# A change to a kernel

A Trainium2 kernel in raw Bass. Each change is traced through the code before it is run; then its result is given, and at the end why.

## The inputs

From the reference program:

~~~python
D_MODEL = 1024
BATCH = 1
SEQ = 512
DEPTH = 2
DEC_BATCH = 8
DEC_SEQ = 8
PAST_LEN = 512
PAGE_SIZE = 128
N_HEADS = 16
HEAD_DIM = D_MODEL // N_HEADS
N_A_LAYERS = DEPTH // 2
N_B_LAYERS = DEPTH - N_A_LAYERS
CONV_A_WIDTH = 31
FFN_CONV_WIDTH = 3
D_FF = ((8 * D_MODEL // 3 + 255) // 256) * 256
Q_BLOCK = 128
EPS = 1e-6
SB_BIAS_INIT = -7.0
kernel_name = 'yoco_conformer_stickbreak_decoder_step'
_drawn_inputs = setup_inputs
def setup_inputs(seed: int = 0) -> dict:
    key = jax.random.key(seed)
    ks = iter(jax.random.split(key, 40))
    def nrm(shape, scale):
        return jax.random.normal(next(ks), shape, jnp.float32) * scale
    def gain(shape):
        return 1.0 + nrm(shape, 0.05)
    n_pages = PAST_LEN // PAGE_SIZE
    n_used = DEC_BATCH * n_pages
    n_phys = n_used + n_used // 4
    page_table = jax.random.permutation(next(ks), n_phys)[:n_used].reshape(DEC_BATCH, n_pages).astype(jnp.int32)
    hd = N_HEADS * HEAD_DIM
    return {
        'x_prompt': nrm((BATCH, SEQ, D_MODEL), 1.0),
        'x_sample': nrm((DEC_BATCH, DEC_SEQ, D_MODEL), 1.0),
        'c_prompt': nrm((BATCH, D_MODEL), 1.0),
        'c_sample': nrm((DEC_BATCH, D_MODEL), 1.0),
        'state_conv_a': nrm((N_A_LAYERS, DEC_BATCH, CONV_A_WIDTH - 1, D_MODEL), 0.5),
        'state_ffn_conv': nrm((DEPTH, DEC_BATCH, FFN_CONV_WIDTH - 1, D_FF), 1.0),
        'cache_k': nrm((n_phys, PAGE_SIZE, N_HEADS, HEAD_DIM), 1.0),
        'cache_v': nrm((n_phys, PAGE_SIZE, N_HEADS, HEAD_DIM), 1.0),
        'page_table': page_table,
        'w_ada': nrm((DEPTH, D_MODEL, 6 * D_MODEL), D_MODEL ** -0.5),
        'b_ada': nrm((DEPTH, 6 * D_MODEL), 0.02),
        'g_pre_mix': gain((DEPTH, D_MODEL)),
        'g_post_mix': gain((DEPTH, D_MODEL)),
        'g_pre_ffn': gain((DEPTH, D_MODEL)),
        'g_post_ffn': gain((DEPTH, D_MODEL)),
        'w_a_in': nrm((N_A_LAYERS, D_MODEL, 2 * D_MODEL), D_MODEL ** -0.5),
        'w_a_dw': nrm((N_A_LAYERS, CONV_A_WIDTH, D_MODEL), CONV_A_WIDTH ** -0.5),
        'b_a_dw': nrm((N_A_LAYERS, D_MODEL), 0.02),
        'ln_a_g': gain((N_A_LAYERS, D_MODEL)),
        'ln_a_b': nrm((N_A_LAYERS, D_MODEL), 0.02),
        'w_a_out': nrm((N_A_LAYERS, D_MODEL, D_MODEL), D_MODEL ** -0.5),
        'g_kv': gain((D_MODEL,)),
        'w_kv': nrm((D_MODEL, 2 * hd), D_MODEL ** -0.5),
        'w_q': nrm((N_B_LAYERS, D_MODEL, hd), 0.5 * D_MODEL ** -0.5),
        'w_o': nrm((N_B_LAYERS, hd, D_MODEL), hd ** -0.5),
        'b_sb': SB_BIAS_INIT + nrm((N_B_LAYERS, N_HEADS), 0.1),
        'w_ffn_up': nrm((DEPTH, D_MODEL, 2 * D_FF), D_MODEL ** -0.5),
        'w_ffn_dw': nrm((DEPTH, FFN_CONV_WIDTH, D_FF), FFN_CONV_WIDTH ** -0.5),
        'b_ffn_dw': nrm((DEPTH, D_FF), 0.02),
        'w_ffn_down': nrm((DEPTH, D_FF, D_MODEL), D_FF ** -0.5),
    }
def setup_inputs(seed=0):
    import zlib
    import numpy as np
    out = dict(_drawn_inputs(seed))
    spreads = {}
    factors = {'ln_a_b': 3.499, 'b_ffn_dw': 5.696}
    for name, (base, spread) in spreads.items():
        noise = np.random.default_rng([zlib.crc32(name.encode()), seed]).standard_normal(out[name].shape)
        drawn = base * np.exp(spread * noise) if base else spread * noise
        out[name] = __import__('jax').numpy.asarray(drawn.astype(out[name].dtype))
    for name, factor in factors.items():
        out[name] = (out[name] * factor).astype(out[name].dtype)
    return out
~~~

## The kernel

This version passes the check below. Parts that the changes do not touch are left out, as marked.

~~~python
from collections import namedtuple
from contextlib import ExitStack
import numpy as np
import concourse.bass as bass
from concourse import mybir
F32 = mybir.dt.float32
F32R = mybir.dt.float32r
BF16 = mybir.dt.bfloat16
I32 = mybir.dt.int32
ALU = mybir.AluOpType
ACT = mybir.ActivationFunctionType
P = 128
D = 1024
C = D // P
TP = 512
NS, TS = 8, 8
TT = TP + NS * TS
HALF = TT // 2
HP = TP - HALF
NB = 1 + NS
DEPTH = 2
# ... lines 22 to 26 left out
WA = 31
# ... lines 28 to 31 left out
MODS = 6 * C
# ... lines 33 to 38 left out
for _name, _n in (("g_pre_mix", 2 * C), ("g_post_mix", 2 * C), ("g_pre_ffn", 2 * C), ("g_post_ffn", 2 * C),
                  ("b_a_dw", C), ("ln_a_g", C), ("ln_a_b", C), ("g_kv", C), ("w_a_dw", C * WA),
# ... lines 41 to 44 left out
ADA_TILES = 4
GROUP = ADA_TILES * 4
GROUPS = DEPTH * MODS // GROUP
PIECES = 2 * C
ADA_RING = 4
QUARTERS = 4
FIRST_CHUNKS = [q + C // 2 * j for q in range(QUARTERS) for j in range(2)]
HN = 3
CONSTS = 21
# ... lines 54 to 60 stand in the diff
DIAGS = [sum(PE_TAPS[:i + 1]) for i in range(C)]
BEFORE_BLOCK = [0] * 2 + [4] * 12 + [0] * 2
# ... lines 63 to 69 stand in the diff
def _blocks_in_order():
    out = [Block("a_in", 0, u, None, 0, C, u, u) for u in range(2 * C)]
    def halves(phase, row, order):
        for h in range(2):
            for pos, n in enumerate(order[h]):
# ... lines 75 to 104 left out
    load, first, slot, prior = [], [], [], []
    held, used = [None] * RING, [-RING + n for n in range(RING)]
    at = {}
# ... lines 108 to 115 left out
        elif not kept and key not in held:
# ... lines 117 to 200 left out
        for out, at in ((made, k), (rounded, k - 1), (low, k - 2)):
# ... lines 202 to 214 left out
def half_cols(h):
    return h * HALF, (h + 1) * HALF
def prompt_cols(h):
    return h * HALF, min((h + 1) * HALF, TP)
def trunk_kernel(nc, x_in, c_in, par_in, b_sb_in, w_ada, w_k8, w_down, state_a, state_f,
                 cache_kt, cache_v, page_table, y_out, conv_a_p, conv_a_s, ffn_tails, k_out, v_out):
    with ExitStack() as ctx:
        cursor = [16512]
        def place(name, shape, dtype=F32, at=None):
            size = int(np.prod(shape[1:])) * (2 if dtype == BF16 else 4)
            size = (size + 31) // 32 * 32
            here = cursor[0] if at is None else at[0]
            if at is None:
                cursor[0] += size
            else:
                at[0] += size
                assert at[0] <= at[1], (name, at)
            return nc.alloc_sbuf_tensor_at(name, shape, dtype, offset=here)
# ... lines 233 to 244 left out
        h_off = cursor[0]
# ... lines 246 to 255 left out
        mean_w = place("mean_w", [P, P])
# ... lines 257 to 267 left out
        tri_at = [y_off, y_off + C * TT * 4]
        tri_f = place("tri_f", [P, P], at=tri_at)
        neg_ones_f = place("neg_ones_f", [P, P], at=tri_at)
        q_t = place("q_t", [P, PAIRS, TT], at=[y_off, y_off + C * TT * 4])
        wide = region(2 * FC * HALF * 4)
        at = wide()
# ... lines 274 to 278 left out
        u_p = place("u_p", [P, C, WA - 1 + TP], at=(at := wide()))
        u_s = place("u_s", [P, C, NS, WA - 1 + TS], at=at)
        diag = [place(f"diag{s}", [P, DIAG_TILE, P], at=at) for s in range(2)]
        ada_w = [place(f"ada_w{s}", [P, C * P], at=at) for s in range(ADA_RING)]
        first_at, last_at = wide(), [y_off + 2 * P * 4 * 2, y_off + C * TT * 4]
        ada_first = ada_w + [place(f"ada_u{j}", [P, C * P], at=first_at) for j in range(6)]
        ada_first += [place(f"ada_y{j}", [P, C * P], at=last_at) for j in range(4)]
        ada_first += [place(f"ada_s{j}", [P, C * P], at=[o, o + C * P * 4])
# ... lines 287 to 292 stand in the diff
        att_new = place("att_new", [P, PAIRS, NS * TS], at=at)
        att_from = at[0]
        temp = region(229368 // 32 * 32 - cursor[0])
        at = temp()
# ... lines 297 to 302 left out
        shared = at[0] - temp()[0]
        s_prod = place("s_prod", [P, NS, TS, WA], at=temp())
        h_first = place("h_first", [P, 2, TP], at=temp())
        c_raw = place("c_raw", [P, C, NB], at=temp())
        sq = place("sq", [P, 2, TT], at=temp(4 * HALF * 4))
        sig = place("sig", [P, TT], at=(at := temp(shared)))
# ... lines 309 to 315 stand in the diff
        x_sq_spare = place("x_sq_spare", [P, 2, HALF], at=list(at))
        cv = place("cv", [P, HALF], at=at)
        val = place("val", [P, HALF], at=at)
# ... lines 319 to 322 left out
        at = [att_from, temp()[1]]
# ... lines 324 to 337 left out
        at = behind_raw(0)
# ... lines 339 to 345 left out
        v_page = [place(f"v_page{t}", [P, D], at=ring_at(w_off, n))
                  for t, n in enumerate((s_one, s_two, RING + s_one, RING + s_two))]
        ps = ctx.enter_context(nc.psum_tensor("ps", [P, 8, 512], F32))
        def slot(s):
# ... lines 350 to 356 stand in the diff
            return ap.rearrange("p (s t) -> p s t", s=NS)
        def seq_all(tile):
            return tile[:, :, TP:TT].rearrange("p c (s t) -> p c s t", s=NS)
        def by_seq(ap):
            return ap.unsqueeze(3).to_broadcast([P, C, NS, TS])
# ... lines 362 to 367 left out
        pair_free = [sem(f"bank_pair_free{s}") for s in range(2)]
        bank_free = [sem(f"bank_free{s}") for s in range(8)]
        ada_in = [sem(f"ada_in{s}") for s in range(ADA_RING)]
        ada_first_in = [sem(f"ada_first_in{n}") for n in range(PIECES)]
        first_sq, first_acc, first_seq, seq_made = (
            sem(n) for n in ("first_x_squared", "first_x_sq_added", "first_seq_step", "seq_products_made"))
        first_copied, first_turned, first_ready, first_coef = (
            sem(f"first_{n}") for n in ("rows_copied", "rows_transposed", "mod_ready", "coefficients"))
        c_ready, ada_done, mod_ready, coef_ready = (
            sem(n) for n in ("c_silu", "ada_piece_done", "mod_ready", "coefficients"))
        mod_copied, mod_turned = sem("mod_rows_copied"), sem("mod_transposed")
        diag_made, taps_pe = sem("tap_diagonals_made"), sem("pe_taps_added")
        sq_ready, sq_used, a_stat, a_rs = (sem(n) for n in ("sq_ready", "sq_summed", "ln_sum_done", "ln_scales"))
# ... lines 381 to 387 left out
        taps, conv_seq, conv_centred, pads_ready = (
            sem(n) for n in ("taps_added", "seq_taps_added", "conv_centred", "pads_zeroed"))
# ... lines 390 to 429 left out
        def _(sp):
            sp.dma_start(x[:], x_in).then_inc(s_x, 16)
            def ada_piece(n):
                if n < PIECES:
                    sp.dma_start(ada_first[n][:], w_ada[n]).then_inc(ada_first_in[n], 16)
                    return
                if n in OWN_TILE or n in OWN_AGAIN:
# ... lines 437 to 446 stand in the diff
                sp.dma_start(ada_w[r % ADA_RING][:], w_ada[n]).then_inc(ada_in[r % ADA_RING], 16)
            def weights(n):
                bl = BLOCKS[LOAD_FIRST[n]]
                src = w_down if bl.phase == "down" else w_k8
                if n >= RING:
                    sp.wait_ge(s_lo, n - RING + 1)
                sp.dma_start(raw[n % RING][:, 0:bl.k * P], src[bl.row]).then_inc(w_in[n % RING], 16)
            for n in range(PIECES):
# ... lines 455 to 459 left out
            piece = PIECES
            for b in range(2 * C):
                for _ in range(BEFORE_BLOCK[b]):
# ... lines 463 to 473 left out
            sp.wait_ge(s_pages, 16)
            sp.wait_ge(s_lo, O_LOAD + 1)
            sp.wait_ge(buffers_free, 1)
            for t in range(PAGES):
                page_load(sp, 0, t, k_page, cache_kt, k_in)
            for i in range(1, NS):
                sp.wait_ge(k_used, i)
                for t in range(PAGES):
                    page_load(sp, i, t, k_page, cache_kt, k_in)
            sp.wait_ge(k_used, NS)
            for n in range(O_LOAD + 2, LOADS):
                weights(n)
            for c in (N_CHAINS - 2, N_CHAINS - 1):
                lo, hi = half_cols(CHAINS[c].half)
                for p in range(C // 2):
                    sp.wait_ge(x_ready, c * (C // 2) + p + 1)
                    sp.dma_start(y_out[:, 2 * p:2 * p + 2, lo:hi], x[:, 2 * p:2 * p + 2, lo:hi]).then_inc(x_stored, 16)
            sp.wait_ge(x_stored, 16 * C)
        @block.tensor
        def _(pe):
            flat = ps[:].rearrange("p b c -> p (b c)")
            def bank_wait(b):
                for kind, k, count in FREE[b]:
                    pe.wait_ge((pair_free if kind == "pair" else bank_free)[k], count)
            def norm_wait(norm, kb, h):
                pe.wait_ge(h_ready, STEP[norm, kb, h] + 1)
# ... lines 500 to 533 left out
            def stat_matmuls(src, start, stop):
                for b in range(2):
                    mm = pe.matmul(ps[:, 2 * STAT + b, 0:HALF], lhsT=mean_w[:], rhs=src[:, b * HALF:(b + 1) * HALF],
                                   start=start, stop=stop)
                return mm
            def x_stat(c):
                bank = ps[:, 2 * STAT + CHAINS[c].half, 0:HALF]
                pe.wait_ge(x_acc, (C // 2) * (c + 1))
                pe.matmul(bank, lhsT=mean_w[:], rhs=x_sum[:, 0, :], start=True, stop=True).then_inc(stat_done, 1)
            def chain_stats(b):
                for c, ch in enumerate(CHAINS):
                    bank = ps[:, 2 * STAT + ch.half, 0:HALF]
                    if b - ch.ended == min(ch.y_stat, len(BLOCKS) - 1 - ch.ended):
                        pe.wait_ge(y_acc, (C - 1) * (c + 1))
                        pe.matmul(bank, lhsT=mean_w[:], rhs=y_sum[ch.half][:], start=True, stop=True)\
# ... lines 549 to 551 left out
            def ada_piece(n):
                kb, h = n % PIECES // 2, n % 2
                if n in OWN_TILE or n in OWN_AGAIN:
# ... lines 555 to 577 stand in the diff
            def conv_taps(i):
                pe.wait_ge(pair_free[1], i + 1)
                pe.wait_ge(diag_made, DIAGS[i])
                if i >= 2:
                    pe.wait_ge(taps, TAP_DONE[i - 2])
                for k in range(PE_TAPS[i]):
                    d = diag[i % 2][:, k, :] if k < DIAG_TILE else diag_more[:, k - DIAG_TILE, :]
                    mm = pe.matmul(ps[:, 4 + i % 2, :], lhsT=d, rhs=u_p[:, i, k:k + TP],
                                   start=(k == 0), stop=(k == PE_TAPS[i] - 1))
                mm.then_inc(taps_pe, 1)
            def first_pieces(q):
                if q >= 2:
                    pe.wait_ge(*quarter(first_copied, mod_copied, q - 2))
                for kb in range(C):
                    n, k = 4 * q + kb // 2, kb % 2
                    if k == 0:
                        pe.wait_ge(ada_first_in[n], 16)
# ... lines 595 to 598 left out
                    if k:
                        mm.then_inc(ada_done, 1)
            def first_turn(q):
                pe.wait_ge(*quarter(first_copied, mod_copied, q))
                if q >= 2:
                    pe.wait_ge(*quarter(first_ready, mod_ready, q - 2))
# ... lines 605 to 611 left out
            stat_matmuls(x_first, True, True).then_inc(a_stat, 1)
# ... lines 613 to 616 left out
            for n, kb in enumerate(FIRST_CHUNKS):
                pe.wait_ge(h_ready, (STEP[0, kb, None] if n % 2 else STEP[0, kb, 1]) + 1)
                both_halves(0, kbs=(kb,))
                both_halves(1, kbs=(kb,))
# ... lines 621 to 623 left out
            def before_block(b):
                for n in range(sum(BEFORE_BLOCK[:b]), sum(BEFORE_BLOCK[:b + 1])):
                    ada_piece(PIECES + n)
            for b in range(2, 2 * C):
# ... lines 628 to 630 left out
                else:
                    both_halves(b, range(C // 2))
                    if PE_TAPS[b // 2 - 1]:
                        conv_taps(b // 2 - 1)
# ... lines 635 to 648 stand in the diff
            def late_pieces(count):
                nonlocal piece
                for n in range(piece, piece + count):
                    ada_piece(n)
# ... lines 653 to 659 stand in the diff
                mm.then_inc(sq_used, 1)
            late_pieces(ADA_RING)
# ... lines 662 to 672 stand in the diff
                ready = None
                if bl.phase in ("a_out", "k", "q") and bl.pos == 0:
                    ready = lambda kb: norm_wait(NORM_OF[bl.phase], kb, bl.half)
                elif bl.phase == "up" and bl.pos == 0:
                    ready = lambda kb: norm_wait(5 if bl.layer else 2, kb, bl.half)
                elif bl.phase == "down" and bl.pos == 0:
                    ready = lambda kb: pe.wait_ge(act_ready, (2 * bl.layer + bl.half) * FC + bl.part * FH + kb + 1)
                one_half(b, ready)
                chain_stats(b)
            for kb in range(C):
# ... lines 683 to 691 stand in the diff
                for kb in range(C):
                    norm_wait(5 if bl.layer else 2, kb, bl.half)
                    one_half(b, kbs=(kb,))
                    one_half(b + 1, kbs=(kb,))
                chain_stats(b)
                chain_stats(b + 1)
            for b in range(2 * C + RING, V0):
# ... lines 699 to 702 left out
                if b == 2 * C + 3:
                    turn_group(GROUPS - 2)
                elif b == 2 * C + 6:
                    turn_group(GROUPS - 1)
                next_block(b)
            def v_block(n, tiles):
                b = V0 + n
                pe.wait_ge(s_lo, LOAD[b] + 1)
                for j in range(2):
                    kb = 2 * (n % 4) + j
                    if n < 4 and 4 in tiles:
                        norm_wait(3, kb, 1)
# ... lines 715 to 921 left out
        def _(act):
# ... lines 923 to 926 left out
            act.activation(c_act[:, :, 0:NB], c_raw[:], ACT.Silu).then_inc(c_ready, 1)
            def split(n):
                s, cols = n % RING, BLOCKS[LOAD_FIRST[n]].k * P
                act.wait_ge(w_in[s], 16 * (n // RING) + 16)
                if RING <= SLOT[n] < C:
                    if BLOCKS[LOAD_FIRST[n]].phase == "a_out":
                        act.wait_ge(conv_stored, 32)
                        if SLOT[n] == C - 1:
                            act.wait_ge(ada_done, PIECES * GROUPS)
# ... lines 936 to 939 left out
                act.activation(w_hi[SLOT[n]][:, 0:cols], raw[s][:, 0:cols], ACT.Copy).then_inc(s_hi, 1)
# ... lines 941 to 944 left out
            def h_step(norm, n, h):
                o = STEP[norm, n, h]
                act.wait_ge(hn_made, o + 1)
                if norm == 0 and h:
                    act.activation(pair_of(h_hi, n)[:, :, TP:TT], pair_of(hn_s, n), ACT.Copy).then_inc(h_hi_ready, 1)
# ... lines 950 to 956 left out
                if n is None:
                    act.activation(h_hi[:, :, TP:TT], hn_s[:], ACT.Copy).then_inc(h_hi_ready, 1)
                    return
                lo, hi = half_cols(h) if norm == 3 else prompt_cols(h)
                if norm == 3:
                    act.activation(h_hi[:, n, lo:hi], hn[o % HN][:, 0:hi - lo], ACT.Copy).then_inc(h_hi_ready, 1)
# ... lines 963 to 971 left out
            def silu_hi(n, h):
                o = STEP[1, n, h]
                act.wait_ge(silu_made, h * C + n + 1)
                lo, hi = half_cols(h)
                act.activation(h_hi[:, n, lo:hi], hn[o % HN][:], ACT.Copy).then_inc(h_hi_ready, 1)
            act.wait_ge(s_const, CONSTS)
            act.wait_ge(s_x, 16)
            for n in range(C):
                if n >= 3:
                    act.wait_ge(first_acc, n - 2)
                act.activation(sq[:, n % 2, :] if n else x_first[:], x[:, n, :], ACT.Square).then_inc(first_sq, 1)
# ... lines 983 to 989 stand in the diff
                    .then_inc(quarter(first_copied, mod_copied, q)[0], 1)
            act.preload_act_table_set(LN_EXP)
            first_copy(0)
            split(0)
            split(1)
            act.wait_ge(a_stat, 1)
            act.activation(two(rs[:]), slot(STAT), ACT.Ln, bias=eps_col[:, 0:1]).then_inc(a_ln, 1)
            act.wait_ge(a_ln, 1)
            act.activation(rs[:], rs[:], ACT.Exp, scale=-0.5).then_inc(a_rs, 1)
# ... lines 999 to 1006 left out
            def seq_products(i, taps_of):
                if taps_of.start == 0:
                    act.wait_ge(pair_free[1], i + 1)
                    if i:
                        act.wait_ge(conv_seq, i)
                for k in taps_of:
                    out, src, w = s_prod[:, :, :, k], u_s[:, i, :, k:k + TS], prm("w_a_dw", i * WA + k)
# ... lines 1014 to 1020 left out
            for i in range(C):
                act.wait_ge(gemm_done, 2 * i + 1)
                if i > 0:
                    act.wait_ge(pair_free[1], i)
                act.activation(two(sig[:]), slot(0), ACT.Sigmoid).then_inc(pair_free[0], 1)
# ... lines 1026 to 1030 left out
                for k in range(min(PE_TAPS[i], DIAG_TILE)):
                    act.activation(diag[i % 2][:, k, :], ident[:], ACT.Copy, scale=prm("w_a_dw", i * WA + k))\
# ... lines 1033 to 1037 left out
                if i == C - 1:
                    act.wait_ge(gemm_done, 2 * C)
                    for k in range(DIAG_TILE, PE_TAPS[i]):
                        act.activation(diag_more[:, k - DIAG_TILE, :], ident[:], ACT.Copy,
                                       scale=prm("w_a_dw", i * WA + k)).then_inc(diag_made, 1)
                if i:
                    seq_products(i - 1, range(ahead, WA))
            seq_products(C - 1, range(0, WA))
            def ln_square(h, p):
                q = h * (C // 2) + p
                lo, hi = half_cols(h)
# ... lines 1049 to 1055 stand in the diff
                    act.preload_act_table_set(LN_EXP)
                act.wait_ge(sq_used, (h + 1) * (C // 2))
                act.activation(rs[:, lo:hi], ps[:, 2 * STAT + h, 0:HALF], ACT.Ln, bias=eps_col[:, 0:1]).then_inc(a_ln, 1)
                act.wait_ge(a_ln, 2 + h)
                act.activation(rs[:, lo:hi], rs[:, lo:hi], ACT.Exp, scale=-0.5).then_inc(a_rs, 1)
            def ln_silu(n, h):
                if n < C:
                    silu_step(n, h)
# ... lines 1064 to 1083 stand in the diff
                lo, hi = half_cols(h)
                act.preload_act_table_set(LN_EXP)
                act.wait_ge(stat_done, e + 1)
                act.activation(rs[:, lo:hi], ps[:, 2 * STAT + h, 0:HALF], ACT.Ln, bias=eps_col[:, 0:1]).then_inc(ln_done, 1)
                act.wait_ge(ln_done, e + 1)
                act.activation(rs[:, lo:hi], rs[:, lo:hi], ACT.Exp, scale=-0.5).then_inc(rs_ready, 1)
            def square_pair(c, p):
                lo, hi = half_cols(CHAINS[c].half)
# ... lines 1092 to 1095 left out
                act.activation((x_sq_spare if spare else x_sq if p else x_sum)[:], x[:, 2 * p:2 * p + 2, lo:hi], ACT.Square).then_inc(xsq_ready, 1)
            def chain_steps(b):
                for c, ch in enumerate(CHAINS):
# ... lines 1099 to 1113 left out
            def drain_y(b):
# ... lines 1115 to 1123 left out
                act.activation(y_sq[pos % 2][:] if pos else y_sum[bl.half][:], bank, ACT.Square).then_inc(ysq_ready, 1)
# ... lines 1125 to 1144 left out
            def drain_value(b):
# ... lines 1146 to 1149 left out
                act.activation(val[:], ps[:, BANK[b], 0:HALF], ACT.Copy).then_inc(bank_free[BANK[b]], 1)
                act.wait_ge(conv_done, g + 1)
                act.activation(ge[:], cv[:], ACT.Gelu_apprx_tanh).then_inc(gelu_done, 1)
            def gated_hi(b):
# ... lines 1154 to 1161 left out
                act.activation(act_hi[:, bl.unit // 2, :], prod[:], ACT.Copy).then_inc(act_hi_done, 1)
            def after_block(b):
# ... lines 1164 to 1170 left out
                elif bl.phase == "k":
                    lo, hi = half_cols(bl.half)
                    act.wait_ge(gemm_done, b + 1)
                    act.activation(k_t[:, bl.unit, lo:hi], ps[:, BANK[b], 0:HALF], ACT.Copy).then_inc(bank_free[BANK[b]], 1)
# ... lines 1175 to 1204 left out
            def softplus_hi(j, i):
# ... lines 1206 to 1208 left out
                act.activation(sp_hi[j][:], att[j][:], ACT.Copy).then_inc(sp_hi_done, 1)
# ... lines 1210 to 1282 left out
        def _(dve):
            def split(n):
                s, cols = SLOT[n], BLOCKS[LOAD_FIRST[n]].k * P
                dve.wait_ge(s_hi, n + 1)
                dve.tensor_tensor(w_lo[s][:, 0:cols], raw[n % RING][:, 0:cols], w_hi[s][:, 0:cols].bitcast(F32),
                                  ALU.subtract).then_inc(s_lo, 1)
# ... lines 1289 to 1292 left out
            def gain_of(name, l):
                return par[:, PAR[name] + l * C:PAR[name] + (l + 1) * C].unsqueeze(2).to_broadcast([P, C, NB])
# ... lines 1295 to 1299 left out
                    .then_inc(coef_ready, 1)
            def bias_mod(g):
                b = par[:, PAR["b_ada"] + g * GROUP:PAR["b_ada"] + (g + 1) * GROUP].rearrange("p (t q) -> p t q", q=4)\
# ... lines 1303 to 1309 stand in the diff
            def norm_make(norm, n, h):
                o = STEP[norm, n, h]
                if norm in COEF:
                    a, count = a_mod[COEF[norm][0]], COEF[norm][1]
                    dve.wait_ge(coef_ready, count)
                if n is None:
# ... lines 1316 to 1318 left out
                    dve.tensor_tensor(hn_s[:], x[:, :, TP:TT], rs[:, TP:TT].unsqueeze(1).to_broadcast([P, C, TT - TP]),
                                      ALU.mult).then_inc(hn_seq, 1)
                    dve.wait_ge(hn_seq, k + 1)
                    dve.tensor_tensor(t, t, by_seq(a[:, :, 1:NB]), ALU.mult).then_inc(hn_seq, 1)
                    dve.wait_ge(hn_seq, k + 2)
                    dve.tensor_tensor(t, t, by_seq(mod[:, layer, at:at + C, 1:NB]), ALU.add).then_inc(hn_made, 1)
                    return
                lo, hi = half_cols(h) if norm in (1, 3) else prompt_cols(h)
                out = hn[o % HN][:, 0:hi - lo]
# ... lines 1328 to 1334 stand in the diff
                    dve.scalar_tensor_tensor(out=out, in0=x[:, n, lo:hi], scalar=scalar, in1=rs[:, lo:hi],
                                             op0=ALU.mult, op1=ALU.mult).then_inc(hn_made, 1)
            def norm_low(norm, n, h):
                o = STEP[norm, n, h]
                dve.wait_ge(h_hi_ready, o + 1)
                if n is None:
                    dve.tensor_tensor(h_lo[:, :, TP:TT], hn_s[:], h_hi[:, :, TP:TT].bitcast(F32), ALU.subtract)\
                        .then_inc(h_ready, 1)
                    return
                lo, hi = half_cols(h) if norm in (1, 3) else prompt_cols(h)
                out, high, src = h_lo[:, n, lo:hi], h_hi[:, n, lo:hi].bitcast(F32), hn[o % HN][:, 0:hi - lo]
                if norm in (1, 3):
                    dve.tensor_tensor(out, src, high, ALU.subtract).then_inc(h_ready, 1)
                else:
                    layer, at = SHIFT[norm]
                    dve.scalar_tensor_tensor(out=out, in0=src, scalar=mod[:, layer, at + n, 0:1], in1=high,
                                             op0=ALU.add, op1=ALU.subtract).then_inc(h_ready, 1)
            dve.wait_ge(s_x, 16)
            for n in range(1, C):
# ... lines 1354 to 1356 left out
                dve.tensor_tensor(x_first[:], x_first[:], sq[:, n % 2, :], ALU.add).then_inc(first_acc, 1)
# ... lines 1358 to 1360 left out
            def first_mod(q):
                b = pair_of(par[:, PAR["b_ada"]:PAR["b_ada"] + C], q), pair_of(par[:, PAR["b_ada"] + C:PAR["b_ada"] + 2 * C], q)
                src = ps[:, 2 * STAT + q % 2, 0:ADA_TILES * NB].rearrange("p (t b) -> p t b", b=NB)
# ... lines 1364 to 1366 left out
                dve.tensor_tensor(scale, src[:, 2:4], b[1].unsqueeze(2).to_broadcast([P, 2, NB]), ALU.add)\
                    .then_inc(quarter(first_ready, mod_ready, q)[0], 1)
                dve.wait_ge(*quarter(first_ready, mod_ready, q))
# ... lines 1370 to 1379 left out
            def first_seq_make(q):
# ... lines 1381 to 1384 left out
                dve.tensor_tensor(t, t, each(pair_of(a_mod[0], q)[:, :, 1:NB]), ALU.mult).then_inc(first_seq, 1)
                dve.wait_ge(first_seq, 2 + q)
                dve.tensor_tensor(t, t, each(pair_of(mod[:, 0, 0:C], q)[:, :, 1:NB]), ALU.add).then_inc(hn_made, 1)
# ... lines 1388 to 1392 left out
            def first_seq_low(q):
                dve.wait_ge(h_hi_ready, STEP[0, q, 1] + 1)
                dve.tensor_tensor(pair_of(h_lo, q)[:, :, TP:TT], pair_of(hn_s, q), pair_of(h_hi, q)[:, :, TP:TT].bitcast(F32),
                                  ALU.subtract).then_inc(h_ready, 1)
            for q in range(QUARTERS):
                first_mod(q)
                if q == 0:
                    dve.wait_ge(a_rs, 1)
# ... lines 1401 to 1410 left out
            def tap(i, n):
# ... lines 1412 to 1418 left out
                last = n - 1 if n <= turn and not odd else n - 2
# ... lines 1420 to 1422 left out
                else:
                    dve.wait_ge(taps, g + max(last, 0) + 1)
# ... lines 1425 to 1436 left out
            def early_taps(i, part):
                if part.start == 0:
                    dve.wait_ge(pair_free[1], i + 1)
# ... lines 1440 to 1444 left out
            def seq_conv(i):
                dve.wait_ge(seq_made, i + 1)
                dve.tensor_reduce(out=seq(y[:, i, TP:TT]), in_=s_prod[:], axis=mybir.AxisListType.X, op=ALU.add)\
                    .then_inc(conv_seq, 1)
            def glu(i):
                dve.wait_ge(pair_free[0], i + 1)
# ... lines 1451 to 1456 left out
                ins.then_inc(pair_free[1], 1)
# ... lines 1458 to 1462 left out
            for i in range(1, C):
                early, made = EARLY_TAPS[i - 1], WA - PE_TAPS[i - 1] + 1
# ... lines 1465 to 1473 left out
                if i < C - 1:
                    split_ahead(2 * i + 1)
                late_taps(i - 1, range(early + late, made))
# ... lines 1477 to 1502 stand in the diff
                m, n = y_number(bl)[1], bl.pos
                if n:
                    dve.wait_ge(ysq_ready, m * C + n + 1)
# ... lines 1506 to 1508 left out
            def scale_pair(c, p):
                ch = CHAINS[c]
                lo, hi = half_cols(ch.half)
                t = y[:, 2 * p:2 * p + 2, lo:hi]
                if p == 0 and ch.half:
                    wait_drained(dve, ch.ended)
                    dve.wait_ge(coef_ready, 2 * ch.r + 2)
                    dve.tensor_tensor(seq_all(y), seq_all(y), by_seq(g_mod[ch.r % 2][:, :, 1:NB]), ALU.mult)\
# ... lines 1517 to 1519 left out
                dve.tensor_tensor(t, t, rs[:, lo:hi].unsqueeze(1).to_broadcast([P, 2, HALF]), ALU.mult).then_inc(y_normed, 1)
# ... lines 1521 to 1534 left out
            def chain_steps(b):
# ... lines 1536 to 1552 left out
                made, _, low = spread_steps(b)
# ... lines 1554 to 1590 left out
            def after_block(b):
# ... lines 1592 to 1613 left out
                if b == V0:
                    dve.wait_ge(mod_ready, GROUPS)
# ... lines 1616 to 1635 left out
            def softplus_lo(j, i):
                dve.wait_ge(sp_hi_done, 2 * i + (j + 1))
                dve.tensor_tensor(sp_lo[j][:], att[j][:], sp_hi[j][:].bitcast(F32), ALU.subtract).then_inc(sp_lo_done, 1)
# ... lines 1639 to 1641 left out
            def seq_o(i):
                dve.wait_ge(seq_o_turned, i + 1)
                for lo in range(2):
                    if lo:
                        dve.wait_ge(seq_hi_done, i + 1)
                    for j in range(2):
                        r = slice(HD * j, HD * j + HD)
                        src = ps[r, 7, 256:384].rearrange("p (a t h q) -> p t a h q", a=2, h=2, q=TS)[:, :, :, j]
# ... lines 1650 to 1724 left out
        def _(pool):
            pool.memset(c_act[:], 0.0).then_inc(pads_ready, 1)
# ... lines 1727 to 1729 left out
            pool.memset(mean_w[:], 1.0 / D).then_inc(s_const, 1)
# ... lines 1731 to 1744 left out
            pool.affine_select(out=four_diag[:], in_=four_diag[:], compare_op=ALU.is_equal, fill=0.0, base=0,
                               pattern=[[-32, ADA_TILES], [-1, NB]], channel_multiplier=1).then_inc(s_const, 1)
# ... lines 1747 to 1764 left out
            pool.wait_ge(ada_done, PIECES)
            pool.dma_start(u_s[:], state_a).then_inc(s_state, 16)
            pool.memset(u_p[:, :, 0:WA - 1], 0.0).then_inc(pads_ready, 1)
            pool.wait_ge(pair_free[1], C)
            pool.dma_start(conv_a_p, u_p[:, :, TP:TP + WA - 1]).then_inc(conv_stored, 16)
# ... lines 1770 to 1804 left out
            pool.wait_ge(mod_ready, GROUPS)
# ... lines 1806 to 1812 left out
            pool.dma_start(v_out[TP:TT], v_n[0:TT - TP, 4, :]).then_inc(kv_stored, 16)
# ... lines 1814 to 1832 left out
            def stage_new(dst, src, i):
                for j in range(2):
                    r = slice(HD * j, HD * j + HD)
                    pool.tensor_copy(dst[r, :, j, :], src[r, :, i * TS:(i + 1) * TS]).then_inc(new_staged, 1)
# ... lines 1837 to 1870 left out
def kernel(**inputs):
# ... lines 1872 to 1897 left out
    w_ada = v["w_ada"].reshape(DEPTH, C, P, GROUPS // DEPTH, 2, C * P).transpose(0, 3, 1, 4, 2, 5).reshape(-1, P, C * P)
# ... lines 1899 to 1932 left out
~~~

## The check

Each version is built for the chip and then run in the instruction-level simulator with its race detector on. The run must end, and the outputs must be finite and agree with the reference within bounds. A version can fail by a data race, a semaphore race, a deadlock, NaN or inf, wrong values, a read of memory that it has not written, or a refusal by the build. The simulator fills memory that was never written with NaN and refuses most reads of bytes that still belong to an earlier tile.

## Change 1, to the kernel above

~~~diff
--- before.py
+++ after.py
@@ -54,7 +54,7 @@
 RING = 3
 PE_TAPS = [0] + [6] * (C - 3) + [7, 16]
 DIAG_TILE = 7
-EARLY_TAPS = [WA - PE_TAPS[0] + 1] + [18] * (C - 3) + [6, 0]
+EARLY_TAPS = [22] + [18] * (C - 3) + [6, 0]
 TURNS_FROM = [1] * (C - 1) + [3]
 TAP_DONE = [sum(WA - n + 1 for n in PE_TAPS[:i + 1]) for i in range(C)]
 PE_SUMS = [sum(n > 0 for n in PE_TAPS[:i + 1]) for i in range(C)]
@@ -63,7 +63,8 @@
 GROUP_END = {5: 1, 9: 2, 13: 3}
 LATE_PIECES = PIECES * 4
 OWN_TILE = range(LATE_PIECES + ADA_RING, LATE_PIECES + ADA_RING + 7)
-OWN_AGAIN = range(OWN_TILE.stop + ADA_RING, OWN_TILE.stop + ADA_RING + 5)
+AGAIN_AT = ((4608, 3), (9216, 4), (13312, 5), (23040, 7), (27648, 7), (32768, 7))
+OWN_AGAIN = range(OWN_TILE.stop + ADA_RING, OWN_TILE.stop + ADA_RING + 6)
 RING_PIECES = [n for n in range(PIECES, PIECES * GROUPS) if n not in OWN_TILE and n not in OWN_AGAIN]
 RING_AT = {n: r for r, n in enumerate(RING_PIECES)}
 Block = namedtuple("Block", "phase layer unit half part k row pos")
@@ -287,6 +288,8 @@
                       for j, o in enumerate((w_off + 2 * FH * P * 4, w_off + 5 * FH * P * 4))]
         ada_own = [place(f"ada_h{j}", [P, C * P], at=[h_off + j * C * P * 4, h_off + (j + 1) * C * P * 4])
                    for j in range(len(OWN_TILE))]
+        ada_again = [place(f"ada_g{j}", [P, C * P], at=[h_off + o, h_off + o + C * P * 4])
+                     for j, (o, _) in enumerate(AGAIN_AT)]
         diag_more = place("diag_more", [P, PE_TAPS[-1] - DIAG_TILE, P], at=[h_off + 7 * C * P * 4, h_off + 9 * C * P * 4])
         k_t = place("k_t", [P, PAIRS, TT], at=(at := wide()))
         v_n = place("v_n", [P, 5, D], at=at)
@@ -309,7 +312,7 @@
         odd_taps = place("odd_taps", [P, TP], at=at)
         mod_t = place("mod_t", [P, 4 * P], at=at)
         c_act = place("c_act", [P, C, 32], at=at)
-        mu = place("mu", [P, TT], at=temp(shared))
+        sq_ln = [place("sq_ln0", [P, TT], at=temp(shared)), place("sq_ln1", [P, TT], at=at)]
         x_first = place("x_first", [P, TT], at=temp(shared))
         g_pad = [place(f"g_pad{j}", [P, WF - 1 + HALF], at=(at if j else (at := temp(shared)))) for j in range(2)]
         g_seq = [place(f"g_seq{j}", [P, NS, WF - 1 + TS], at=at) for j in range(2)]
@@ -350,7 +353,7 @@
             return ps[:, 2 * s:2 * s + 2, 0:HALF]
         def two(ap):
             return ap.rearrange("p (b t) -> p b t", b=2)
-        STAT = 2
+        STAT, MEAN_BANK = 2, (0, 3)
         def prm(name, index, count=1):
             return par[:, PAR[name] + index:PAR[name] + index + count]
         def seq(ap):
@@ -437,10 +440,10 @@
                     again = n in OWN_AGAIN
                     j = n - (OWN_AGAIN if again else OWN_TILE).start
                     if again:
-                        sp.wait_ge(ada_done, OWN_TILE.start + j + 1)
+                        sp.wait_ge(ada_done, OWN_TILE.start + AGAIN_AT[j][1])
                     else:
                         sp.wait_ge(gemm_done, 2 * C)
-                    sp.dma_start(ada_own[j][:], w_ada[n]).then_inc(ada_first_in[ADA_RING + j], 16)
+                    sp.dma_start((ada_again if again else ada_own)[j][:], w_ada[n]).then_inc(ada_first_in[ADA_RING + j], 16)
                     return
                 r = RING_AT[n]
                 sp.wait_ge(ada_done, (RING_PIECES[r - ADA_RING] if r >= ADA_RING else r) + 1)
@@ -555,23 +558,27 @@
                     again = n in OWN_AGAIN
                     j = n - (OWN_AGAIN if again else OWN_TILE).start
                     pe.wait_ge(ada_first_in[ADA_RING + j], 48 if again else 32)
-                    w = ada_own[j]
+                    w = (ada_again if again else ada_own)[j]
                 else:
                     r = RING_AT[n]
                     pe.wait_ge(ada_in[r % ADA_RING], 16 * (r // ADA_RING + 1))
                     w = ada_w[r % ADA_RING]
-                if n % PIECES == 0:
+                last = n // PIECES == GROUPS - 1
+                if n % PIECES == 0 and last:
+                    pe.wait_ge(mod_ready, GROUPS - 2)
+                elif n % PIECES == 0:
                     pe.wait_ge(mod_copied, n // PIECES)
                 for j in range(2):
                     t = 2 * h + j
-                    mm = pe.matmul(ps[32 * t:32 * t + 32, 6, :], lhsT=c_act[:, kb, :], rhs=w[:, j * 512:(j + 1) * 512],
+                    mm = pe.matmul(ps[32 * t:32 * t + 32, 7 if last else 6, :], lhsT=c_act[:, kb, :], rhs=w[:, j * 512:(j + 1) * 512],
                                    start=(kb == 0), stop=(kb == C - 1), skip_group_check=True)
                 mm.then_inc(ada_done, 1)
             def turn_group(g):
                 pe.wait_ge(mod_copied, g + 1)
                 pe.wait_ge(mod_ready, g)
                 for q in range(4):
-                    mm = pe.matmul(ps[:, 7, q * ADA_TILES * NB:(q + 1) * ADA_TILES * NB], lhsT=mod_t[:, q * P:(q + 1) * P],
+                    mm = pe.matmul(ps[:, 6 if g >= GROUPS - 2 else 7, q * ADA_TILES * NB:(q + 1) * ADA_TILES * NB],
+                                   lhsT=mod_t[:, q * P:(q + 1) * P],
                                    rhs=four_diag[:].rearrange("p a b -> p (a b)"), start=(q == 0), stop=True,
                                    skip_group_check=True)
                 mm.then_inc(mod_turned, 1)
@@ -635,14 +642,14 @@
                     both_halves(b, range(C // 2, C))
                 if b in GROUP_END:
                     turn_group(GROUP_END[b])
-            def mean_sum(n):
+            def mean_sum(n, h):
                 if n == 0:
-                    pe.wait_ge(pair_free[0], C)
+                    pe.wait_ge(pair_free[h], C)
                 pe.wait_ge(taps, TAP_DONE[n])
-                pe.wait_ge(conv_seq, n + 1)
-                for h in range(2):
-                    mm = pe.matmul(ps[:, h, 0:HALF], lhsT=mean_w[:], rhs=y[:, n, h * HALF:(h + 1) * HALF],
-                                   start=(n == 0), stop=(n == C - 1))
+                if h:
+                    pe.wait_ge(conv_seq, n + 1)
+                mm = pe.matmul(ps[:, MEAN_BANK[h], 0:HALF], lhsT=mean_w[:], rhs=y[:, n, h * HALF:(h + 1) * HALF],
+                               start=(n == 0), stop=(n == C - 1))
                 if n == C - 1:
                     mm.then_inc(a_stat, 1)
             piece = LATE_PIECES
@@ -653,7 +660,7 @@
                 piece += count
             def square_sum(h, p):
                 pe.wait_ge(sq_ready, h * (C // 2) + p + 1)
-                pair = two(sq[:, p % 2, :])
+                pair = two(sq_ln[p % 2][:])
                 for j in range(2):
                     mm = pe.matmul(ps[:, 2 * STAT + h, 0:HALF], lhsT=mean_w[:], rhs=pair[:, j, :],
                                    start=(p + j == 0), stop=(p == C // 2 - 1 and j == 1))
@@ -662,11 +669,13 @@
             conv_taps(C - 1)
             late_pieces(len(OWN_TILE))
             for n in range(C):
-                mean_sum(n)
+                mean_sum(n, 0)
+                if n < C - 1:
+                    mean_sum(n, 1)
             late_pieces(ADA_RING)
             for p in range(C // 2):
                 square_sum(0, p)
-            square_sum(1, 0)
+            mean_sum(C - 1, 1)
             late_pieces(len(OWN_AGAIN))
             def next_block(b):
                 bl = BLOCKS[b]
@@ -683,9 +692,10 @@
                 norm_wait(1, kb, 0)
                 for b in range(2 * C, 2 * C + RING):
                     one_half(b, kbs=(kb,))
-                if kb in (1, 3, 5):
-                    square_sum(1, (kb + 1) // 2)
-                late_pieces(1)
+                if kb % 2 == 0:
+                    square_sum(1, kb // 2)
+                else:
+                    late_pieces(2)
             late_pieces(PIECES * GROUPS - piece)
             def up_pair(b):
                 bl = BLOCKS[b]
@@ -983,7 +993,7 @@
             def copy_group(g):
                 act.wait_ge(ada_done, PIECES * (g + 1))
                 act.wait_ge(mod_turned, g)
-                act.activation(mod_t[:], ps[:, 6, :], ACT.Copy).then_inc(mod_copied, 1)
+                act.activation(mod_t[:], ps[:, 7 if g == GROUPS - 1 else 6, :], ACT.Copy).then_inc(mod_copied, 1)
             def first_copy(q):
                 act.wait_ge(ada_done, 4 * (q + 1))
                 act.activation(mod_t[:, q * P:(q + 1) * P], ps[:, 6 + q % 2, 0:P], ACT.Copy)\
@@ -1049,7 +1059,7 @@
                 act.wait_ge(conv_centred, q + 1)
                 if q >= 2:
                     act.wait_ge(sq_used, q - 1)
-                act.activation(two(sq[:, p % 2, :]), y[:, 2 * p:2 * p + 2, lo:hi], ACT.Square).then_inc(sq_ready, 1)
+                act.activation(two(sq_ln[p % 2][:]), y[:, 2 * p:2 * p + 2, lo:hi], ACT.Square).then_inc(sq_ready, 1)
             def ln_scale(h):
                 lo, hi = half_cols(h)
                 if h:
@@ -1064,20 +1074,16 @@
                 if n:
                     silu_hi(n - 1, h)
             act.preload_act_table_set(LN_EXP)
-            act.wait_ge(a_stat, 2)
-            for h in range(2):
-                lo, hi = half_cols(h)
-                act.activation(mu[:, lo:hi], ps[:, h, 0:HALF], ACT.Copy).then_inc(a_rs, 1)
             for p in range(C // 2):
                 ln_square(0, p)
-            ln_square(1, 0)
             ln_scale(0)
+            for n in range(C + 1):
+                if n == 3:
+                    act.wait_ge(ada_done, OWN_AGAIN.stop)
+                ln_silu(n, 0)
+                if n % 2:
+                    ln_square(1, n // 2)
             copy_group(GROUPS - 2)
-            act.wait_ge(ada_done, OWN_AGAIN.stop)
-            for n in range(C + 1):
-                ln_silu(n, 0)
-                if n in (1, 3, 5):
-                    ln_square(1, (n + 1) // 2)
             ln_scale(1)
             def stat_scale(c, what):
                 e, h = STAT_AT[c, what], CHAINS[c].half
@@ -1303,7 +1309,7 @@
                     .unsqueeze(3).to_broadcast([P, ADA_TILES, 4, NB])
                 out = mod[:].rearrange("p l c b -> p (l c b)")[:, g * GROUP * NB:(g + 1) * GROUP * NB]\
                     .rearrange("p (t q b) -> p t q b", q=4, b=NB)
-                src = ps[:, 7, 0:GROUP * NB].rearrange("p (q t b) -> p t q b", q=4, b=NB)
+                src = ps[:, 6 if g >= GROUPS - 2 else 7, 0:GROUP * NB].rearrange("p (q t b) -> p t q b", q=4, b=NB)
                 dve.wait_ge(mod_turned, g + 1)
                 dve.tensor_tensor(out, src, b, ALU.add).then_inc(mod_ready, 1)
             COEF = {0: (0, 1), 2: (1, 3), 4: (0, 5), 5: (1, 7)}
@@ -1328,7 +1334,7 @@
                 if o >= HN:
                     dve.wait_ge(h_ready, o - HN + 1)
                 if norm == 1:
-                    dve.wait_ge(a_rs, 4 + h)
+                    dve.wait_ge(a_rs, 2 + h)
                     dve.tensor_tensor(out, y[:, n, lo:hi], rs[:, lo:hi], ALU.mult).then_inc(hn_made, 1)
                 else:
                     scalar = prm("g_kv", n) if norm == 3 else a[:, n, 0:1]
@@ -1477,26 +1483,36 @@
                 seq_conv(i - 1)
             split_ahead(2 * C - 1)
             early_taps(C - 1, range(0, WA - PE_TAPS[C - 1] + 1))
-            seq_conv(C - 1)
             dve.wait_ge(mod_ready, GROUPS - 2)
             gate_coef(0, 0, 2 * C, "g_post_mix")
             scale_coef(1, 0, 4 * C, "g_pre_ffn")
             gate_coef(1, 0, 5 * C, "g_post_ffn")
             scale_coef(0, 1, C, "g_pre_mix")
             dve.wait_ge(taps, TAP_DONE[C - 1])
+            def centre(h, p):
+                lo, hi = half_cols(h)
+                dve.wait_ge(a_stat, 2 + h)
+                t = y[:, 2 * p:2 * p + 2, lo:hi]
+                dve.tensor_tensor(t, t, ps[:, MEAN_BANK[h], 0:HALF].unsqueeze(1).to_broadcast([P, 2, HALF]), ALU.subtract)\
+                    .then_inc(conv_centred, 1)
+            for p in range(C // 2):
+                centre(0, p)
+            seq_conv(C - 1)
             dve.wait_ge(conv_seq, C)
-            for h in range(2):
-                lo, hi = half_cols(h)
-                dve.wait_ge(a_rs, 2 + h)
-                for p in range(C // 2):
-                    t = y[:, 2 * p:2 * p + 2, lo:hi]
-                    dve.tensor_tensor(t, t, mu[:, lo:hi].unsqueeze(1).to_broadcast([P, 2, HALF]), ALU.subtract)\
-                        .then_inc(conv_centred, 1)
-            dve.wait_ge(conv_centred, C)
+            for p in range(2):
+                centre(1, p)
+            dve.wait_ge(conv_centred, C // 2)
             for n in range(C + 2):
                 if n < C:
                     norm_make(1, n, 0)
+                if n == 2:
+                    for p in range(2, C // 2):
+                        centre(1, p)
                 if n >= 2:
+                    if n == 2:
+                        dve.wait_ge(ada_done, OWN_TILE.stop)
+                    if n == 4:
+                        dve.wait_ge(ada_done, OWN_AGAIN.stop)
                     norm_low(1, n - 2, 0)
             def drain_y(b):
                 bl = BLOCKS[b]
~~~

### Trace

1. Hunks in order.
- `EARLY_TAPS[0]` goes from 32 to 22.
- `AGAIN_AT` is new. `OWN_AGAIN` grows to 6, so it is 79..84.
- `ada_again` holds six 4096-byte tiles in the h region.
- `mu` goes, and `sq_ln` takes its place.
- `MEAN_BANK=(0,3)` is new.
- The SP reload waits become `OWN_TILE.start + AGAIN_AT[j][1]`.
- The PE puts group 5 in bank 7 behind `mod_ready`. Turns of groups 4 and 5 go to bank 6.
- `mean_sum` is split by half, and `square_sum` reads `sq_ln` and moves.
- The kb loop alternates squares with pairs of pieces.
- ACT loses the two mu copies, moves `copy_group(4)` down and its `ada_done` wait to n==3.
- `bias_mod` reads bank 6 for groups 4 and 5. The `a_rs` wait becomes 2+h.
- DVE centres straight from PSUM, with `seq_conv(7)` between the halves.

2. Taps. Unit 0 makes 31-0+1 = 32 steps. With early 22, the rest falls to `late_taps(i - 1, range(early + late, made))` and the omitted lines before it. Unit 0 still finishes before `early_taps(1)`, so the running count `TAP_DONE` keeps its meaning. How `late` is chosen is not printed, but units 1 to 5 already run 18 early of 26.

3. Again tiles against own tiles. Own j occupies 4096j..4096j+4096, and `diag_more` 28672..33280.
- j0, 4608..8704, meets own 1 and 2; it waits 68+3 = 71, so 68, 69 and 70 are done.
- j1, 9216..13312, meets own 2 and 3; it waits 72.
- j2, 13312..17408, meets own 3 and 4; it waits 73.
- j3, 23040..27136, meets own 5 and 6; it waits 75.
- j4, 27648..31744, meets own 6 and `diag_more`; it waits 75.
- j5, 32768..36864, meets `diag_more`; it waits 75.

`conv_taps(C - 1)` stands before the own pieces on PE, and matmuls complete in program order, as the Trainium skill's TensorE page states. The tiles do not overlap each other.

4. Their semaphores. `ada_first_in[4+j]` reaches 16, 32, then 48. Can a reload increment before PE passes the wait for 32? Every wait count exceeds j (3>0, 4>1, 5>2, 7>3, 7>4, 7>5), so piece 68+j is already consumed. j=5 uses index 9, which had its own-tile load. Closed.

5. Ring. `RING_PIECES` holds 16..67 at r 0..51, 75..78 at 52..55, and 85..95 at 56..66. Piece 85 waits `ada_done` 76 and 89 waits 86. PE runs 64..67, 68..74, 75..78, 79..84, then 85/86, 87/88, 89/90, 91/92 in the kb loop, then 93..95. The total of 96 holds. SP's interleaving with weights is partly left out.

6. h rows against the pieces. A row is 2304 bytes, h_lo starting at 18432 if the two tiles are adjacent. Rows 0 and 1 of h_hi end at 4608; in h_lo they are 18432..23040. No again tile touches either. ACT writes row 0 at n=1 and row 1 at n=2 without an `ada_done` wait. Can own 0 and 1 still be read? `ln_scale(0)` waits `sq_used` 4, and `square_sum(0,3)` follows piece 78 on PE, so they are finished. `silu_hi(2)` at n=3 follows the wait for 85. DVE's `norm_low` of row 0 waits 75 and of row 2 waits 85.

7. Banks 6 and 7. Piece 80 writes bank 7 after `mod_ready` 4, meaning groups 1..3 were read by `bias_mod`. Group 4 stays in bank 6 until `copy_group(4)`. `turn_group(4)` writes bank 6 after `mod_copied` 5, and `turn_group(5)` after `mod_ready` 5. `copy_group(5)` reads bank 7 after `ada_done` 96. Each turn starts with `start=(q == 0)`, which clears the bank's bits; the other three use disjoint columns. The printed users of both banks are ordered; whether an early block's `BANK` is 6 or 7 is left out.

8. Means. Half 0 is bank 0 after `pair_free[0]` 8; half 1 is bank 3 after `pair_free[1]` 8. Columns 0..287 contain only prompt data, so `TAP_DONE` suffices. Half 1 adds `conv_seq`. `a_stat` goes 1, 2, 3, matching `2 + h`. `centre(0,p)` writes columns below 288 while `seq_conv(7)` writes 512..575. Each centre has one PSUM input, which is legal for VectorE.

9. Do the following blocks overwrite bank 3 while centre reads it? PE needs `norm_wait(1, 0, 0)`. `norm_low(1,0,0)` is behind `centre(1,2)` and `centre(1,3)` in the strict FIFO of VectorE. Its increment comes after those reads.

10. Deadlock trips. DVE centres half 0; ACT squares; PE sums 4 pairs, and DVE meanwhile does `seq_conv(7)`, whose products ACT issued earlier. PE then runs `mean_sum(7,1)`, giving `a_stat` 3. DVE centres (1,0) and (1,1). ACT n=1 squares p=0 with `conv_centred` 5 and `sq_used` 3 available. PE kb=0 sums it, giving 5. n=3 needs 6 and 4. n=5 needs 7 and 5; the 7 comes at DVE n==2. n=7 needs 8 and 6; the 6 comes at kb=2, needing only ACT n=3. The last sum at kb=6 gives 8, which `ln_scale(1)` needs. No cycle among the printed waits.

11. Removed waits. DVE's `conv_centred` 8 became 4, enough for half 0. Half 1 reads y after `a_rs` 3, which follows `sq_used` 8 and so `conv_centred` 8. With the mu copies gone, `a_rs` counts 1, 2, 3, agreeing with `2 + h`.

12. Space and reuse. The old `sq` (temp 4608..9216) overlaps `s_prod` (0..7936), which `seq_conv(7)` now reads late. The new `sq_ln` starts at `shared`, over dead `sig`, and its second tile lies after `c_act`, so it leaves `mod_t` and `c_act` alone. Is `rs` inside `s_prod`'s bytes? `ln_scale(0)` is not ordered against `seq_conv(7)`, but the placement of `rs` is left out. `hn` is first rewritten by DVE after `wait_ge(conv_seq, C)`. `g_pad` shares bytes with `sq_ln0`; who fills its pads and after what wait is left out too.

13. Weighing. No printed line gives a fault. The riskiest new access is ACT's early write of h_hi rows 0 and 1 beside the six reloads. It is closed by the 4608 offset; the later rows are closed by `act.wait_ge(ada_done, OWN_AGAIN.stop)` at n==3. What remains is a race through bytes under `s_prod` or `sq_ln0` whose placement or waits are unseen. The forecast is a pass.

Verdict before the run: it passes the check (chance of passing: 73 in 100).

### Result

The version passed the check. It also gave the right result on a Trainium2 chip.

## Why change 1 passed

A near version failed with a data race:

~~~text
RaceCondition: Single-core race (core 0)
WRITE(sq_149) without proper synchronization with prior op READ(s_prod_146) which is DVE instruction #313, but this WRITE is only synchronized with DVE instructions through #309.
Prior Instruction I-17089 : DVE TensorReduce wait:S[seq_products_made]>=8 out=[dt.float32@y_81_set+4544:[[4608, 128], [1, 64]]] in=[dt.float32@s_prod_146_set:[[1984, 128], [31, 64], [1, 31]]] op=AluOpType.add axis=AxisListType.X  update:S[seq_taps_added]++1
[cut]
~~~

From that version to this one:

~~~diff
--- before.py
+++ after.py
@@ -313,4 +313,5 @@
         mod_t = place("mod_t", [P, 4 * P], at=at)
         c_act = place("c_act", [P, C, 32], at=at)
+        sq_ln = [place("sq_ln0", [P, TT], at=temp(shared)), place("sq_ln1", [P, TT], at=at)]
         x_first = place("x_first", [P, TT], at=temp(shared))
         g_pad = [place(f"g_pad{j}", [P, WF - 1 + HALF], at=(at if j else (at := temp(shared)))) for j in range(2)]
@@ -660,5 +661,5 @@
             def square_sum(h, p):
                 pe.wait_ge(sq_ready, h * (C // 2) + p + 1)
-                pair = two(sq[:, p % 2, :])
+                pair = two(sq_ln[p % 2][:])
                 for j in range(2):
                     mm = pe.matmul(ps[:, 2 * STAT + h, 0:HALF], lhsT=mean_w[:], rhs=pair[:, j, :],
@@ -1059,5 +1060,5 @@
                 if q >= 2:
                     act.wait_ge(sq_used, q - 1)
-                act.activation(two(sq[:, p % 2, :]), y[:, 2 * p:2 * p + 2, lo:hi], ACT.Square).then_inc(sq_ready, 1)
+                act.activation(two(sq_ln[p % 2][:]), y[:, 2 * p:2 * p + 2, lo:hi], ACT.Square).then_inc(sq_ready, 1)
             def ln_scale(h):
                 lo, hi = half_cols(h)
~~~

The fragile place is the late `seq_conv(C - 1)`, which now follows the four `centre(0, p)` steps. It still reads `s_prod`, 8·8·31·4 = 7936 bytes from the start of `temp`. ACT may square half 0 as soon as its `act.wait_ge(conv_centred, q + 1)` passes, which for the first pair needs only the first centre.

In the near version that square went into `sq`, placed at `temp(4 * HALF * 4)`, bytes 4608..9216. It therefore overlapped `s_prod` in 4608..7936. The message names this pair: a write of `sq_149` against the DVE TensorReduce I-17089, DVE instruction #313, reading `s_prod_146`. Its output offset 4544 is 7·576 + 512, which is unit 7. The write was ordered only through #309. That is likely the first centre, since the reduction stands four DVE instructions later.

This version squares into `sq_ln`, placed by `temp(shared)` and behind `c_act`. The lines that fix `shared` are left out, but the clean run shows no conflict there. The rule comes from the message: a wait on an earlier DVE instruction does not cover a later read. In the kernel before the change, `seq_conv(C - 1)` came before every centre, so `conv_centred` covered it.

The trace in hindsight. The forecast was right, and step 12 decided it: it set old `sq` at 4608..9216 against `s_prod` at 0..7936 and saw that `sq_ln` leaves those bytes. Step 13 still named the h rows as the riskiest access; the near run shows that the `s_prod` overlap was a real one.

Step 10 is false in "needing only ACT n=3". Before kb=2 reaches its square, PE also passes pieces 85 and 86 at kb=1 and `norm_wait(1, 2, 0)`, whose DVE step waits for `ada_done` 85. The order still closes.

The run settles, for the simulator, the open doubts on `rs`, on `g_pad`, and on users of banks 6 and 7. Steps 2, 5, 7 and 12 rested partly on left-out lines.

To carry over. When a read is moved later on one engine, check which semaphore count another engine waits for before writing any buffer that shares those bytes. A count raised by an earlier instruction of the same queue does not cover the moved read.
